# A change to a kernel

A Trainium2 kernel in raw Bass. Each change is traced through the code before it is run; then its result is given, and at the end why.

## The inputs

From the reference program:

~~~python
D_MODEL = 2048
BATCH = 1
SEQ = 512
DEPTH = 1
DEC_BATCH = 8
DEC_SEQ = 4
PAST_LEN = 4096
PAGE_SIZE = 128
N_META = 16
NORM_EPS = 1e-6
A_WIDTH = D_MODEL
A_HEAD = 64
A_HEADS = A_WIDTH // A_HEAD
DECAY_LORA = max(32, int(round(1.8 * D_MODEL ** 0.5 / 32)) * 32)
AAA_LORA = max(32, int(round(1.8 * D_MODEL ** 0.5 / 32)) * 32)
LNX_EPS = 64e-5
B_HEADS = 4
B_KDIM = D_MODEL // 2
B_VDIM = D_MODEL
B_HK = B_KDIM // B_HEADS
B_HV = B_VDIM // B_HEADS
GATE_LORA = 16
GATE_TAU = 16.0
CHUNK = 64
SHIFT_COLS = 3 * A_WIDTH + DECAY_LORA + AAA_LORA
SHIFT_SPLITS = (A_WIDTH, 2 * A_WIDTH, 3 * A_WIDTH, 3 * A_WIDTH + DECAY_LORA)
REST_SIZES = (A_WIDTH, B_KDIM, B_KDIM, B_VDIM, GATE_LORA, B_VDIM, D_MODEL, D_MODEL)
REST_SPLITS = tuple(int(i) for i in np.cumsum(REST_SIZES)[:-1])
N_COLS = SHIFT_COLS + sum(REST_SIZES)
kernel_name = "hybrid_rwkv7_gla_gated_decoder_step"
_drawn_inputs = setup_inputs
def setup_inputs(seed: int = 0) -> dict:
    key = jax.random.key(seed)
    ks = jax.random.split(key, 24)
    nrm = lambda k, s, sc: jax.random.normal(k, s, jnp.float32) * sc
    D = D_MODEL
    return {
        "x_prompt": nrm(ks[0], (BATCH, SEQ, D), 1.0),
        "x_sample": nrm(ks[1], (DEC_BATCH, DEC_SEQ, D), 1.0),
        "state_rwkv": nrm(ks[2], (DEPTH, DEC_BATCH, A_HEADS, A_HEAD, A_HEAD), 0.5),
        "state_shift": nrm(ks[3], (DEPTH, DEC_BATCH, SHIFT_COLS), 1.0),
        "state_gla": nrm(ks[4], (DEPTH, DEC_BATCH, B_HEADS, B_HK, B_HV), 1.0),
        "meta_tokens": nrm(ks[5], (N_META, D), 1.0),
        "norm_pre": 1.0 + nrm(ks[6], (DEPTH, D), 0.05),
        "w_in": nrm(ks[7], (DEPTH, D, N_COLS), D ** -0.5),
        "rwkv_mu": jax.random.uniform(ks[8], (DEPTH, SHIFT_COLS), jnp.float32, 0.0, 1.0),
        "rwkv_w0": jax.random.uniform(ks[9], (DEPTH, A_WIDTH), jnp.float32, -6.0, 0.0),
        "rwkv_w2": nrm(ks[10], (DEPTH, DECAY_LORA, A_WIDTH), DECAY_LORA ** -0.5),
        "rwkv_a0": nrm(ks[11], (DEPTH, A_WIDTH), 0.1),
        "rwkv_a2": nrm(ks[12], (DEPTH, AAA_LORA, A_WIDTH), AAA_LORA ** -0.5),
        "rwkv_k_k": 0.85 + nrm(ks[13], (DEPTH, A_WIDTH), 0.05),
        "rwkv_k_a": 1.0 + nrm(ks[14], (DEPTH, A_WIDTH), 0.05),
        "rwkv_r_k": nrm(ks[15], (DEPTH, A_HEADS, A_HEAD), 0.1),
        "rwkv_lnx_w": 1.0 + nrm(ks[16], (DEPTH, A_WIDTH), 0.05),
        "rwkv_lnx_b": nrm(ks[17], (DEPTH, A_WIDTH), 0.01),
        "gla_gk_w2": nrm(ks[18], (DEPTH, GATE_LORA, B_KDIM), GATE_LORA ** -0.5),
        "gla_gk_b": nrm(ks[19], (DEPTH, B_KDIM), 0.1),
        "gla_norm_w": 1.0 + nrm(ks[20], (DEPTH, B_HV), 0.05),
        "w_out": nrm(ks[21], (DEPTH, D, D), D ** -0.5),
        "norm_post": 1.0 + nrm(ks[22], (DEPTH, D), 0.05),
    }
def setup_inputs(seed=0):
    import zlib
    import numpy as np
    out = dict(_drawn_inputs(seed))
    spreads = {}
    factors = {'rwkv_lnx_b': 8.0}
    for name, (base, spread) in spreads.items():
        noise = np.random.default_rng([zlib.crc32(name.encode()), seed]).standard_normal(out[name].shape)
        drawn = base * np.exp(spread * noise) if base else spread * noise
        out[name] = __import__('jax').numpy.asarray(drawn.astype(out[name].dtype))
    for name, factor in factors.items():
        out[name] = (out[name] * factor).astype(out[name].dtype)
    return out
~~~

## The kernel

This version passes the check below. Parts that the changes do not touch are left out, as marked.

~~~python
from contextlib import ExitStack
from itertools import chain
import numpy as np
import concourse.bass as bass
from concourse import mybir
F32 = mybir.dt.float32
F32R = mybir.dt.float32r
I32 = mybir.dt.int32
ACT = mybir.ActivationFunctionType
ALU = mybir.AluOpType
MUL, ADD, SUB, MIN, MAX = ALU.mult, ALU.add, ALU.subtract, ALU.min, ALU.max
ds = bass.ds
P = 128
D = 2048
KT = D // P
META, SEQ, NSEQ, TS = 16, 512, 8, 4
# ... lines 17 to 19 left out
HALF = T // 2
C = 64
NC = 9
NF = 8
TAIL = TP - NF * C
LAST = T - NF * C
# ... lines 26 to 31 left out
BH, BK_, BV = 4, 256, 512
COL_ZA = SHIFT
COL_Q = COL_ZA + D
COL_K = COL_Q + D // 2
COL_V = COL_K + D // 2
COL_GLO = COL_V + D
COL_ZB = COL_GLO + GLORA
# ... lines 39 to 45 stand in the diff
class Signal:
    def __init__(self, ctx, nc, name, per=0):
        self.sem, self.name, self.per = ctx.enter_context(nc.semaphore(name)), name, per
        self.count = self.bias = 0
    def next(self, i):
        self.count += 1
        return self.at(i, self.count)
    def at(self, i, k):
        assert k + self.bias > 0, self.name
        return i * self.per + (k + self.bias)
# ... lines 56 to 59 left out
def build(nc, x_prompt, x_sample, state_rwkv, state_shift, state_gla, meta_tokens, norm_pre, w_in, rwkv_mu, rwkv_w0,
# ... lines 61 to 63 left out
    with ctx:
        def sb(name, shape, dt=F32):
            return ctx.enter_context(nc.sbuf_tensor(name, shape, dt))
        def sig(name, per=0):
            return Signal(ctx, nc, name, per)
        psum = ctx.enter_context(nc.psum_tensor("psum", [P, 8, 512], F32))
        bank = [psum[:, n, :] for n in range(8)]
# ... lines 71 to 75 left out
        ident = sb("ident", [P, P])
# ... lines 77 to 105 left out
        def bc(ap, n, axis=1):
            u = ap.unsqueeze(axis)
            shape = list(u.shape)
            shape[axis] = n
            return u.to_broadcast(shape)
        class Projection:
# ... lines 112 to 130 left out
            def split_lo(self, eng, i, mine, t, width=P, halves=(0, 1)):
                for half in halves:
                    eng.wait_ge(self.hi.sem, self.hi.at(i, 2 * t + half + 1))
                    ks = slice(half * KT // 2, (half + 1) * KT // 2)
                    self.lo.count = 2 * t + half
                    eng.tensor_tensor(w_lo[t % 2][:, ks, 0:width], raw[half][:, :, 0:width],
                                           w_hi[t % 2][:, ks, 0:width].bitcast(F32), SUB).then_inc(self.lo.sem, 1)
                    eng.wait_ge(self.lo.sem, self.lo.next(i))
            def steps(self, pe, i, t, width=P, first=0, tokens=HALF):
                for half in range(2):
                    cols = slice(first + half * tokens, first + (half + 1) * tokens)
                    for k in range(KT):
# ... lines 143 to 149 left out
                        mm = pe.matmul(out, lo, act_hi[:, k, cols], start=False, stop=(k == KT - 1))
# ... lines 151 to 166 left out
        a_pool, a_ones, a_eps = sig("a_pool"), sig("a_ident"), sig("a_eps")
        v_order, s_order = sig("a_vector"), sig("a_scalar")
        waited = sig("waited")
        rows_of = [P, P, P, P, LAST]
        with nc.Block() as block:
# ... lines 172 to 193 left out
            def _(pool):
# ... lines 195 to 213 left out
                for s in range(NSEQ):
# ... lines 215 to 217 left out
                    while at < (s + 1) * 48:
                        m = min((s + 1) * 48, (at // P + 1) * P) - at
                        src = state_shift[0, s, (at - s * 48) * P:(at - s * 48 + m) * P].rearrange("(j c) -> j c", c=P)
# ... lines 221 to 264 left out
            def _(dve):
# ... lines 266 to 282 left out
                def parameters():
# ... lines 284 to 293 left out
                    dve.tensor_scalar(derived[:, 32:48], params[:, K_A:K_A + 16], -1.0, 1.0, MUL, ADD).then_inc(mine.sem, 1)
# ... lines 295 to 311 left out
            def _(pe):
                pe.wait_ge(a_ones.sem, 1)
                for t in range(5):
                    n = rows_of[t]
                    pe.wait_ge(a_xs.sem, t + 1)
                    for g in range(4):
                        if t:
                            pe.wait_ge(a_lo.sem, 4 * (t - 1) + g + 1)
                        for k in range(4):
                            mm = pe.transpose(bank[g][:, k * P:k * P + n], x_in[t][0:n, (4 * g + k) * P:(4 * g + k + 1) * P],
                                              ident[0:n, 0:n])
                        mm.then_inc(a_tr.sem, 1)
                    if t == 1:
                        pe.wait_ge(load_c.sem, load_c.total)
                        for n in range(5):
# ... lines 327 to 329 left out
                            pe.transpose(bank[4 + n % 3][:, 0:w], prow[0:w, n, :], ident[0:w, 0:w]).then_inc(a_par.sem, 1)
        def shift_buffers(z):
            return z[:, 1 + TP:ZW].rearrange("p (s t) -> p s t", s=NSEQ)
        def to_shift_buffer(eng, i, mine, proj, t, z, n=P, halves=(0, 1)):
            proj.evacuated.count = 2 * t + halves[0]
            if 0 in halves:
                eng.wait_ge(proj.half.sem, proj.half.at(i, 2 * t + 1))
                nc.scalar.copy(z[0:n, 1:1 + HALF], bank[0][0:n, 0:HALF]).then_inc(proj.evacuated.sem, 1)
# ... lines 338 to 341 left out
            nc.scalar.copy(z[0:n, 1 + HALF:1 + TP], bank[1][0:n, 0:TP - HALF]).then_inc(mine.sem, 1)
            eng.wait_ge(mine.sem, mine.next(i))
            nc.scalar.copy(shift_buffers(z)[0:n, :, 1:], bank[1][0:n, TP - HALF:HALF].rearrange("p (s t) -> p s t", s=NSEQ)).then_inc(proj.evacuated.sem, 1)
            eng.wait_ge(proj.evacuated.sem, proj.evacuated.next(i))
        def token_shift(eng, i, mine, z, out, mu, n=P, done=None, scratch=None):
# ... lines 347 to 351 left out
            eng.scalar_tensor_tensor(out=out[0:n, 0:TP], in0=scratch[0:n, 0:TP], scalar=mu, in1=z[0:n, 1:1 + TP],
                                          op0=MUL, op1=ADD).then_inc(mine.sem, 1)
            eng.wait_ge(mine.sem, mine.next(i))
            signal = done or mine
            eng.scalar_tensor_tensor(out=seqs(out)[0:n], in0=seqs(scratch)[0:n], scalar=mu, in1=z5[0:n, :, 1:],
                                          op0=MUL, op1=ADD).then_inc(signal.sem, 1)
            eng.wait_ge(signal.sem, signal.next(i))
# ... lines 359 to 365 stand in the diff
            def _(pool):
                mine, i = g_order, 0
                for t in range(2):
# ... lines 369 to 380 left out
            def _(act):
                mine, i = s_order, 0
                pb.split_hi(act, 0, mine, 1, widths[1], landed=48)
                for half in range(2):
                    act.wait_ge(pb.half.sem, pb.half.at(i, half + 1))
                    nc.scalar.copy(gate_low[:, half * HALF:(half + 1) * HALF], bank[half][LORA:LORA + GLORA, 0:HALF]).then_inc(mine.sem, 1)
# ... lines 387 to 443 left out
        def own(name, per=0):
# ... lines 445 to 448 left out
        pd = Projection("d", 6)
# ... lines 450 to 455 left out
        v_order, s_order, g_order = own("c_vector", DCV), own("c_scalar", DCS), own("c_pool", DCG)
# ... lines 457 to 489 left out
        with nc.Block() as block:
            @block.sync
            def _(sp):
                sp.sem_inc(pc.lo.sem, 2)
                def load(i, t):
                    n = t % 12
                    first, step, n = ((COL_K, BK_, n), (COL_Q, BK_, n - 2), (COL_V, BV, n - 4), (COL_ZB, BV, n - 8))[
# ... lines 497 to 620 left out
            def _(act):
                act.sem_inc(pc.half.sem, 3)
                act.sem_inc(tail_root.sem, 1)
                activation, copy = nc.scalar.activation, nc.scalar.copy
                def evacuate(i, t, half):
# ... lines 626 to 629 left out
                    src, cols = bank[half][:, 0:HALF], slice(half * HALF, (half + 1) * HALF)
# ... lines 631 to 808 left out
            def _(dve):
                tt, stt = dve.tensor_tensor, dve.scalar_tensor_tensor
# ... lines 811 to 1030 left out
            def _(pe):
                pe.sem_inc(pc.evacuated.sem, 2)
                mm, tr = pe.matmul, pe.transpose
# ... lines 1034 to 1063 left out
                def head_of(i, last=False):
                    fill = chain(*(pc.steps(pe, i, t) for t in range(4, 12 if last else 16)), rwkv_tiles() if last else ())
                    def run(n):
                        for _ in range(n):
                            next(fill, None)
# ... lines 1069 to 1093 left out
                    def turn_v(n):
                        pe.wait_ge(pc.evacuated.sem, pc.evacuated.at(i, 2 * (4 + n) + 2))
                        pe.sem_inc(waited.sem, 1)
                        if n:
                            pe.wait_ge(v_rows_ready.sem, v_rows_ready.at(i, n))
                            pe.sem_inc(waited.sem, 1)
                        turn_rows(v_b[n % 2], v_turned)
# ... lines 1101 to 1234 left out
        ar.at = 2 * ZW
# ... lines 1236 to 1239 left out
        ar.at = early
        n_d, t_d, x2, t2, t_full, inv = (ar(NC, C) for _ in range(6))
        af = ar(NC, P)
        assert ar.at <= middle
        ar.at = early
# ... lines 1245 to 1247 left out
        ar.at = middle
        bonus, gate, y_t, tg, ob = (ar(T) for _ in range(5))
        a_r, b_k = ar(NC, P), ar(NC, P)
        gram = ar(NC, 2, P)
        state8_in = gram[:, 0:4].rearrange("p c h t -> p (c h t)").rearrange("p (s k) -> p s k", s=NSEQ)
        slots = gram.rearrange("p c h t -> p (c h) t")
        uv = ar(NC, P)
        causal = ar(2, P)
# ... lines 1256 to 1261 left out
        s8, s8_new = ar(NSEQ, C), ar(NSEQ, C)
# ... lines 1263 to 1268 left out
        v_order, s_order, g_order = sig("d_vector", DV), sig("d_scalar", DS), sig("d_pool", DG)
# ... lines 1270 to 1272 left out
        k_squared, square_sum, key_norm = sig("d_k_squared", 1), sig("d_square_sum", 1), sig("d_key_norm", 1)
        cum_ready, exps = sig("d_cum", 1), sig("d_exps", 3)
        rk_ready, rk_sum, bonus_done = sig("d_rk", 1), sig("d_rk_sum", 1), sig("d_bonus", 1)
# ... lines 1276 to 1284 stand in the diff
        map_done, gain_done, map_ready, gain_ready, r_ready = sig("d_map_done", 1), sig("d_gain_done", 1), sig("d_map", 1), sig("d_gain", 1), sig("d_r_seen", 1)
        y_state, y_ready, s_done, s_ready = sig("d_y_state", 1), sig("d_y_ready", 1), sig("d_s_done", NF), sig("d_s_ready", NF)
        uv8_ready = sig("d_uv8", 2)
# ... lines 1288 to 1305 left out
        def high_part(act, j):
            act.wait_ge(load_m[j // LAST_TURN].sem, 16)
            nc.scalar.copy(act_hi[:, j, :], act_lo[:, j, :].bitcast(F32)).then_inc(m_hi.sem, 1)
# ... lines 1309 to 1322 left out
        def chunked(ap):
            return ap[:, 0:NF * C].rearrange("p (c t) -> p c t", c=NF)
        LAST_TURN = NPAIR - 1
        CROSSED = 4
        CHUNK_ORDER = (4, 0, 5, 1, 6, 2, 7, 3, 8)
        def pair(b, c, n):
            at = 512 + (c - CROSSED) * C
            return psum[:, b:b + 2, :].rearrange("p b x -> p (b x)")[:, at:at + n * C]
# ... lines 1331 to 1337 stand in the diff
        with nc.Block() as block:
            @block.sync
            def _(sp):
# ... lines 1341 to 1349 left out
            def _(pool):
                def seed(eng, i, mine, t):
                    seeded.count = t if t < 6 else t - 3
                    first = (16, 0, 32)[t % 6] + t // 6
                    pool.tensor_copy(shift_buffers(z_[t % 2])[:, :, 0],
                                     shift_in[:, 0:384].rearrange("p (s j) -> p s j", j=48)[:, :, ds(i + first, 1)].rearrange(
# ... lines 1356 to 1377 left out
                pool.memset(causal, 1.0).then_inc(mine.sem, 1)
# ... lines 1379 to 1496 left out
            def _(act):
# ... lines 1498 to 1505 left out
                def turn_of(i, last=False):
# ... lines 1507 to 1541 left out
                    def tanh_gate_of(t, signal):
                        for half in range(2):
# ... lines 1544 to 1546 left out
                            if t == 5:
                                act.wait_ge(inv_b.sem, inv_b.at(i, 6))
                            signal.count = half if t == 3 else 2 * t + half
                            nc.scalar.activation(tg[:, half * HALF:(half + 1) * HALF], bank[half][:, 0:HALF], ACT.Tanh, scale=0.5).then_inc(signal.sem, 1)
# ... lines 1551 to 1561 stand in the diff
                    act.wait_ge(decays_ready.sem, decays_ready.at(i, 1))
                    act.wait_ge(a_rows_done.sem, a_rows_done.at(i, 1))
                    nc.scalar.copy(af[:, :, 0:C], pair(4, 0, NC).rearrange("p (c k) -> p c k", k=C)).then_inc(af_read.sem, 1)
                    act.wait_ge(af_read.sem, af_read.next(i))
                    act.wait_ge(from_v_done.sem, from_v_done.at(i, 1))
                    nc.scalar.copy(af[:, :, C:P], pair(2, 0, NC).rearrange("p (c k) -> p c k", k=C)).then_inc(af_read.sem, 1)
# ... lines 1568 to 1589 stand in the diff
                    nc.scalar.copy(p_t[0:C, 0], pq[:, :, 0:C]).then_inc(mine.sem, 1)
                    act.wait_ge(mine.sem, mine.next(i))
                    nc.scalar.copy(uv[0:C, :, 0:C], pq[:, :, C:P]).then_inc(p_ready.sem, 1)
# ... lines 1593 to 1596 left out
                    nc.scalar.copy(y_t[:, 0:NF * C], bank[7]).then_inc(mine.sem, 1)
                    act.wait_ge(mine.sem, mine.next(i))
                    nc.scalar.copy(y_t[:, NF * C:T], bank[6][:, C:C + LAST]).then_inc(y_ready.sem, 1)
# ... lines 1600 to 1611 left out
                    def states_out(n):
                        act.wait_ge(out_turned.sem, out_turned.at(i, n + 1))
                        w = 4 if n < 2 else 1
                        nc.scalar.copy(state_out[0:C, 4 * n:4 * n + w, :], bank[2 + n % 2][0:C, 0:w * P].rearrange("p (s k) -> p s k", s=w)).then_inc(out_read.sem, 1)
# ... lines 1616 to 1634 left out
            def _(dve):
# ... lines 1636 to 1642 left out
                def turn_of(i, last=False):
# ... lines 1644 to 1646 left out
                    tt, stt, ts = dve.tensor_tensor, dve.scalar_tensor_tensor, dve.tensor_scalar
                    col = lambda at: params[:, ds(i + at, 1)]
                    dve.wait_ge(low_read.sem, low_read.at(i, 1))
                    ts(lw, lw, 1.0, DECAY, ADD, MUL).then_inc(mine.sem, 1)
                    dve.wait_ge(mine.sem, mine.next(i))
                    dve.tensor_tensor_scan(cum, chunk_start[:, :], lw, 0.0, MUL, ADD).then_inc(mine.sem, 1)
                    dve.wait_ge(mine.sem, mine.next(i))
                    tt(exc, cum, lw, SUB).then_inc(cum_ready.sem, 1)
                    dve.wait_ge(cum_ready.sem, cum_ready.next(i))
                    dve.wait_ge(low_read.sem, low_read.at(i, 2))
                    ts(a_t, a_t, 1.0, 0.5, ADD, MUL).then_inc(mine.sem, 1)
# ... lines 1658 to 1669 left out
                    ts(sq, a_t, col(K_A), derived[:, ds(i + 32, 1)], MUL, ADD).then_inc(mine.sem, 1)
                    dve.wait_ge(mine.sem, mine.next(i))
                    tt(k_t, k_t, sq, MUL).then_inc(mine.sem, 1)
# ... lines 1673 to 1679 left out
                    tt(a_t, a_t, kk_t, MUL).then_inc(mine.sem, 1)
                    dve.wait_ge(mine.sem, mine.next(i))
                    for part, (x, e, out, sign) in enumerate(((kk_t, exc, a_r, -1.0), (r_t, e_t, a_r, 1.0), (a_t, cum, b_k, 1.0), (k_t, cum, b_k, 1.0))):
                        o = (part % 2) * C
                        stt(out=out[:, 0:NF, o:o + C], in0=chunked(x), scalar=sign, in1=chunked(e), op0=MUL, op1=MUL).then_inc(mine.sem, 1)
                        dve.wait_ge(mine.sem, mine.next(i))
                        signal = products if part == 3 else mine
                        stt(out=out[:, NF, o:o + LAST], in0=x[:, NF * C:T], scalar=sign, in1=e[:, NF * C:T], op0=MUL, op1=MUL).then_inc(signal.sem, 1)
                        dve.wait_ge(signal.sem, signal.next(i))
                    dve.wait_ge(rk_sum.sem, rk_sum.at(i, 1))
                    for half in range(2):
                        cols = slice(half * HALF, (half + 1) * HALF)
                        signal = bonus_done if half else mine
                        tt(bonus[:, cols], v_t[:, cols], bank[2 + half][:, 0:HALF], MUL).then_inc(signal.sem, 1)
                        dve.wait_ge(signal.sem, signal.next(i))
                    pd.split_lo(dve, i, mine, 4)
                    for half in range(2):
                        dve.wait_ge(tanh_gate.sem, tanh_gate.at(i, half + 1))
                        pd.evacuated.count = 6 + half
                        cols = slice(half * HALF, (half + 1) * HALF)
                        stt(out=gate[:, cols], in0=tg[:, cols], scalar=1.0, in1=bank[half][:, 0:HALF], op0=ADD, op1=MUL).then_inc(pd.evacuated.sem, 1)
# ... lines 1701 to 1710 stand in the diff
                    tt(t_full[:, 0:NF, :], pair(6, 0, NF).rearrange("p (c t) -> p c t", c=NF), bc(lower[:, 0, :], NF), MUL).then_inc(mine.sem, 1)
                    dve.wait_ge(mine.sem, mine.next(i))
                    tt(t_full[:, NF, :], pair(6, NF, 1), lower[:, 1, :], MUL).then_inc(mine.sem, 1)
                    dve.wait_ge(mine.sem, mine.next(i))
                    tt(t_d, t_full, bc(block16, NC), MUL).then_inc(mine.sem, 1)
                    dve.wait_ge(mine.sem, mine.next(i))
                    for h in range(2):
                        for cs, at in ((slice(0, CROSSED), 64 - 64 * h), (slice(CROSSED, NC), 64 * h)):
                            tt(n_d[at:at + 64, cs], gram[0:64, cs, h, 0:C], bc(block16[0:64], cs.stop - cs.start), MUL).then_inc(mine.sem, 1)
                            dve.wait_ge(mine.sem, mine.next(i))
                    for h in range(2):
                        tt(inv[64 * h:64 * h + 64, 0:CROSSED], gram[0:64, 0:CROSSED, h, 0:C], bc(block16[0:64], CROSSED), MUL).then_inc(mine.sem, 1)
                        dve.wait_ge(mine.sem, mine.next(i))
                    tt(inv[:, 0:CROSSED], inv[:, 0:CROSSED], bc(eye2, CROSSED), ADD).then_inc(mine.sem, 1)
                    dve.wait_ge(mine.sem, mine.next(i))
                    tt(inv[:, CROSSED:NC], n_d[:, CROSSED:NC], bc(eye2, NC - CROSSED), ADD).then_inc(inv_ready.sem, 1)
                    dve.wait_ge(inv_ready.sem, inv_ready.next(i))
                    dve.wait_ge(af_read.sem, af_read.at(i, 2))
                    tt(af[:, NF, C:P], af[:, NF, C:P], bank[5][:, 5 * C:6 * C], ADD).then_inc(af_ready.sem, 1)
# ... lines 1730 to 1762 stand in the diff
                    dve.tensor_copy(p_t[0:C, 1], pq[:, :, 0:C]).then_inc(mine.sem, 1)
                    dve.wait_ge(mine.sem, mine.next(i))
                    dve.tensor_copy(uv[0:C, :, C:P], pq[:, :, C:P]).then_inc(q_ready.sem, 1)
                    dve.wait_ge(q_ready.sem, q_ready.next(i))
                    dve.wait_ge(p_ready.sem, p_ready.at(i, 1))
                    ts(uv_tail, uv[:, NF, :], member[:, 0:1], None, MUL).then_inc(tail_ready.sem, 1)
# ... lines 1769 to 1771 left out
                    tt(m_t, maps[:, :, 0:C], bc(eye2, NC), ADD).then_inc(map_ready.sem, 1)
                    dve.wait_ge(map_ready.sem, map_ready.next(i))
                    dve.wait_ge(gain_done.sem, gain_done.at(i, 1))
                    tt(n_t, psum[:, 5:7, :].rearrange("p b x -> p (b x)")[:, 0:NC * C].rearrange("p (c t) -> p c t", c=NC),
                       decays[:, 0:NC].unsqueeze(2).to_broadcast([P, NC, C]), MUL).then_inc(gain_ready.sem, 1)
                    dve.wait_ge(gain_ready.sem, gain_ready.next(i))
                    tt(a_r[:, :, C:P], a_r[:, :, C:P], maps[:, :, C:P], ADD).then_inc(r_ready.sem, 1)
                    dve.wait_ge(r_ready.sem, r_ready.next(i))
                    dve.wait_ge(load_ob.sem, load_ob.at(i, 16))
                    def merge_gate(half):
                        dve.wait_ge(pd.evacuated.sem, pd.evacuated.at(i, 11 + half))
                        cols = slice(half * HALF, (half + 1) * HALF)
                        stt(out=ob[:, cols], in0=tg[:, cols], scalar=1.0, in1=ob[:, cols], op0=ADD, op1=MUL).then_inc(mine.sem, 1)
                        dve.wait_ge(mine.sem, mine.next(i))
                    merge_gate(0)
                    for c in range(1, NC):
                        dve.wait_ge(s_done.sem, s_done.at(i, c))
                        stt(out=states[:, c, :], in0=bank[2][:, 0:C], scalar=decays[:, c:c + 1], in1=n_t[:, c, :], op0=MUL, op1=ADD).then_inc(s_ready.sem, 1)
# ... lines 1790 to 1792 left out
                    for h in range(2):
                        tt(uv8[h], bc(uv[:, NF, 64 * h:64 * h + 64], NSEQ), member[:, 1:].unsqueeze(2).to_broadcast([P, NSEQ, C]), MUL).then_inc(uv8_ready.sem, 1)
                        dve.wait_ge(uv8_ready.sem, uv8_ready.next(i))
                    dve.wait_ge(s8_done.sem, s8_done.at(i, 1))
                    tt(s8_new, s8, bank[3].rearrange("p (s v) -> p s v", s=NSEQ), ADD).then_inc(mine.sem, 1)
                    dve.wait_ge(mine.sem, mine.next(i))
                    tt(s8_new, s8_new, decays[:, NC:NC + NSEQ].unsqueeze(2).to_broadcast([P, NSEQ, C]), MUL).then_inc(s8_next.sem, 1)
# ... lines 1800 to 1803 left out
                    for half in range(2):
                        cols = slice(half * HALF, (half + 1) * HALF)
                        signal = centred if half else mine
                        stt(out=y_t[:, cols], in0=bank[4 + half][:, 0:HALF], scalar=-1.0 / HEAD, in1=y_t[:, cols], op0=MUL, op1=ADD).then_inc(signal.sem, 1)
# ... lines 1808 to 1816 left out
                    tt(y_t, y_t, e_t, MUL).then_inc(mine.sem, 1)
                    dve.wait_ge(mine.sem, mine.next(i))
                    ts(y_t, y_t, col(LN_W), col(LN_B), MUL, ADD).then_inc(mine.sem, 1)
                    dve.wait_ge(mine.sem, mine.next(i))
                    tt(y_t, y_t, bonus, ADD).then_inc(mine.sem, 1)
                    dve.wait_ge(mine.sem, mine.next(i))
                    tt(y_t, y_t, gate, MUL).then_inc(mine.sem, 1)
                    dve.wait_ge(mine.sem, mine.next(i))
                    stt(out=y_t, in0=y_t, scalar=0.25, in1=ob, op0=MUL, op1=ADD).then_inc(merged.sem, 1)
# ... lines 1826 to 1834 left out
            def _(pe):
                def turn_of(i, last=False):
                    mm, tr = pe.matmul, pe.transpose
                    head = [slice(0, 64), slice(64, P)]
# ... lines 1839 to 1847 left out
                    def head_sums(x, b, signal):
                        for half in range(2):
                            m = mm(bank[b + half][:, 0:HALF], head_ones[:, :], x[:, half * HALF:(half + 1) * HALF], start=True, stop=True)
# ... lines 1851 to 1864 left out
                    if i == 0:
                        pe.wait_ge(masks.sem, masks.count)
                        pe.sem_inc(waited.sem, 1)
# ... lines 1868 to 1874 stand in the diff
                        for _ in range(n):
                            next(fill, None)
                    pe.wait_ge(products.sem, products.at(i, 1))
# ... lines 1878 to 1888 stand in the diff
                            m = tr(out[:, (c % 4) * P:(c % 4 + 1) * P], v_pad[:, c * C:(c + 2) * C], ident[:, :])
                        m.then_inc(v_turned.sem, 1)
                    def half_of(c, h, crossed):
                        return head[1 - h if crossed and c < CROSSED else h]
                    def each(b, left, right, signal=None, crossed=(1, 1), keep=False):
                        for c in CHUNK_ORDER:
                            for identity in ((False, True) if keep and c < CROSSED else (False,)):
                                for h in range(2):
                                    out = pair(b, c, 1)[half_of(c, h, crossed[1])]
                                    at = half_of(c, h, crossed[0])
                                    m = mm(out, eye2[at] if identity else left(c)[at], right(c)[at], start=not identity,
                                           stop=identity or not keep or c >= CROSSED)
# ... lines 1901 to 1921 stand in the diff
                    pe.sem_inc(waited.sem, 1)
                    for s in range(NSEQ):
                        for h in range(2):
                            m = mm(bank[5][head[h], 5 * C:6 * C], a8g[head[h], 1 + s, :], s8[head[h], s, :], start=(s == 0), stop=(s == NSEQ - 1),
                                   skip_group_check=True)
                    m.then_inc(a_rows_done.sem, 1)
                    pe.wait_ge(gram_read.sem, gram_read.at(i, 2))
                    pe.sem_inc(waited.sem, 1)
                    each(6, lambda c: a_r[:, c, 0:C], lambda c: b_k[:, c, 0:C], t_done, crossed=(0, 1))
# ... lines 1931 to 1971 stand in the diff
                    pe.sem_inc(waited.sem, 1)
# ... lines 1973 to 1979 stand in the diff
                        each(6, of(t_full), of(inv), crossed=(1, 0))
                        each(4, of(inv), lambda c: eye2, inv_mm, crossed=(1, 0))
                        run(4)
                        pe.wait_ge(inv_b.sem, inv_b.at(i, 6 + 2 * n))
                        pe.sem_inc(waited.sem, 1)
                        pe.wait_ge(inv_a.sem, inv_a.at(i, 4 + n))
                        pe.sem_inc(waited.sem, 1)
                        each(2, of(n_d), of(t2), inv_mm, crossed=(0, 1))
                        run(4)
                    pe.wait_ge(inv_b.sem, inv_b.at(i, 9))
                    pe.sem_inc(waited.sem, 1)
                    for c in range(NC):
                        for h in range(2):
                            m = mm(bank[2 + 3 * h + c // 4][0:C, c % 4 * P:(c % 4 + 1) * P], inv[half_of(c, h, 1), c, :], af[half_of(c, h, 1), c, :], start=True, stop=True)
                    m.then_inc(pq_done.sem, 1)
                    run(5)
# ... lines 1996 to 2061 left out
                    def turn_states(n):
                        for s in range(4 if n < 2 else 1):
                            src = s8_new[:, 4 * n + s, :] if n < 2 else states[:, NF, :]
# ... lines 2065 to 2086 left out
        squares, sums = ar(5, NPAIR), ar(5)
        v_order, s_order, a_order = sig("e_vector"), sig("e_scalar"), sig("e_scalar_loop", 6)
# ... lines 2089 to 2098 left out
        with nc.Block() as block:
# ... lines 2100 to 2114 left out
            def _(pool):
# ... lines 2116 to 2127 left out
                for t, n in token_rows:
# ... lines 2129 to 2132 left out
                    src = x_prompt[0, t * P:(t + 1) * P, :] if t < 4 else x_sample.rearrange("s t d -> (s t) d")
# ... lines 2134 to 2267 left out
~~~

## The check

Each version is built for the chip and then run in the instruction-level simulator with its race detector on. The run must end, and the outputs must be finite and agree with the reference within bounds. A version can fail by a data race, a semaphore race, a deadlock, NaN or inf, wrong values, a read of memory that it has not written, or a refusal by the build. The simulator fills memory that was never written with NaN and refuses most reads of bytes that still belong to an earlier tile. The race detector takes semaphore waits and drains, with what follows from them, as order. Queue order serves between TensorE's matmuls and transposes, except in the row-tile case below; on another engine it does not order a compute instruction's write after an earlier compute instruction's read, whatever the distance. It also counts as data races, when nothing orders them, two engines on one PSUM bank and 32-partition quadrant, reads included; two matmuls from different row tiles of one tiling mode into one bank and quadrant; and two Pool instructions in which different Q7 cores both read or both write the same 16 partitions, the cores being counted from each operand's start partition. A wait on an engine's compute instruction covers its earlier compute instructions. Most reads of SBUF or PSUM bytes last written under another tensor's name are refused, padding included.

## Change 1, to the kernel above

~~~diff
--- before.py
+++ after.py
@@ -39,7 +39,7 @@
 COL_GA = COL_ZB + D
 COL_GB = COL_GA + D
 ZW = 1 + TP + NSEQ * (TS + 1)
-DV, DS, DG = 55, 11, 5
+DV, DS, DG = 54, 10, 5
 DED = 2
 DCV, DCS, DCG = 66, 24, 3
 DECAY = -0.5 * float(np.exp(-0.5))
@@ -359,7 +359,7 @@
         ar = Arena()
         zb_ = [ar(ZW) for _ in range(2)]
         scratch = ar(T)
-        v_order, s_order, g_order = sig("b_vector"), sig("b_scalar"), sig("b_pool")
+        g_order = a_pool
         seeded, shifted, saved = sig("b_seeded"), sig("b_shifted"), sig("b_saved")
         with nc.Block() as block:
             @block.gpsimd
@@ -1276,9 +1276,9 @@
         products, tanh_gate = sig("d_products", 1), sig("d_tanh_gate", 2)
         decays_ready, a8_ready = sig("d_decays", 1), sig("d_a8", 1)
         gram_done, gram_read, v_turned, v_read = sig("d_gram_done", 3), sig("d_gram_read", 3), sig("d_v_turned", 3), sig("d_v_read", 3)
-        bk_turned, bk_read = sig("d_bk_turned", 1), sig("d_bk_read", 1)
+        bk_turned, bk8_read, bk_read = sig("d_bk_turned", 1), sig("d_bk8_read", 1), sig("d_bk_read", 1)
         s8_turned, s8_ready = sig("d_s8_turned", 1), sig("d_s8_ready", 1)
-        inv_mm, inv_a, inv_b, inv_ready = sig("d_inverse_products", 8), sig("d_inverse_scalar", 5), sig("d_inverse_vector", 9), sig("d_inverse_start", 1)
+        inv_mm, inv_a, inv_b, inv_ready = sig("d_inverse_products", 10), sig("d_inverse_scalar", 5), sig("d_inverse_vector", 9), sig("d_inverse_start", 1)
         t_done, a_rows_done, from_v_done = sig("d_t_done", 1), sig("d_a_rows_done", 1), sig("d_from_v_done", 1)
         af_read, af_ready = sig("d_af_read", 2), sig("d_af_ready", 1)
         pq_done, p_ready, q_ready, tail_ready = sig("d_pq_done", 1), sig("d_p_ready", 1), sig("d_q_ready", 1), sig("d_uv_tail", 1)
@@ -1331,7 +1331,7 @@
         MERGE_AT = 4
         def recount():
             for s in (v_order, s_order, g_order, seeded, shifted, saved, low_read, k_squared, key_norm, cum_ready, exps, rk_ready,
-                      bonus_done, products, tanh_gate, decays_ready, a8_ready, gram_read, v_read, bk_read, s8_ready, inv_a, inv_b,
+                      bonus_done, products, tanh_gate, decays_ready, a8_ready, gram_read, v_read, bk8_read, bk_read, s8_ready, inv_a, inv_b,
                       inv_ready, af_read, af_ready, p_ready, q_ready, tail_ready, map_ready, gain_ready, r_ready, y_ready, s_ready,
                       uv8_ready, s8_next, centred, squared, root, merged, out_read):
                 s.count = 0
@@ -1551,11 +1551,11 @@
                             act.wait_ge(signal.sem, signal.next(i))
                     tanh_gate_of(3, tanh_gate)
                     act.wait_ge(s8_turned.sem, s8_turned.at(i, 1))
-                    nc.scalar.copy(s8, bank[6].rearrange("p (s v) -> p s v", s=NSEQ)).then_inc(s8_ready.sem, 1)
+                    nc.scalar.copy(s8, bank[5].rearrange("p (s v) -> p s v", s=NSEQ)).then_inc(s8_ready.sem, 1)
                     act.wait_ge(s8_ready.sem, s8_ready.next(i))
                     for g in range(3):
                         act.wait_ge(v_turned.sem, v_turned.at(i, g + 1))
-                        cs, src = (slice(4 * g, 4 * g + 4), bank[4 + g]) if g < 2 else (slice(NF, NC), bank[4][:, 0:P])
+                        cs, src = (slice(4 * g, 4 * g + 4), bank[4 + g]) if g < 2 else (slice(NF, NC), bank[3][:, 0:P])
                         nc.scalar.copy(uv[C:P, cs, :], src[C:P].rearrange("p (c k) -> p c k", k=P)).then_inc(v_read.sem, 1)
                         act.wait_ge(v_read.sem, v_read.next(i))
                     pd.split_hi(act, i, mine, 5)
@@ -1568,22 +1568,21 @@
                     act.wait_ge(af_read.sem, af_read.next(i))
                     act.wait_ge(inv_ready.sem, inv_ready.at(i, 1))
                     act.wait_ge(bk_turned.sem, bk_turned.at(i, 1))
-                    for g in range(3):
+                    for g, b, signal in ((2, 4, bk8_read), (0, 2, mine), (1, 3, bk_read)):
                         n = 8 if g < 2 else 2
-                        signal = bk_read if g == 2 else mine
-                        nc.scalar.copy(slots[:, 8 * g:8 * g + n, 0:C], bank[2 + g][:, 0:n * C].rearrange("p (s k) -> p s k", k=C)).then_inc(signal.sem, 1)
+                        nc.scalar.copy(slots[:, 8 * g:8 * g + n, 0:C], bank[b][:, 0:n * C].rearrange("p (s k) -> p s k", k=C)).then_inc(signal.sem, 1)
                         act.wait_ge(signal.sem, signal.next(i))
                     def to_sbuf(out, b, signal):
                         nc.scalar.copy(out, pair(b, 0, NC).rearrange("p (c t) -> p c t", c=NC)).then_inc(signal.sem, 1)
                         act.wait_ge(signal.sem, signal.next(i))
-                    for n, out in enumerate((x2, n_d, x2)):
-                        act.wait_ge(inv_mm.sem, inv_mm.at(i, n + 1))
+                    for group, out in ((1, x2), (2, n_d), (4, x2)):
+                        act.wait_ge(inv_mm.sem, inv_mm.at(i, group))
                         to_sbuf(out, 6, inv_a)
                     tanh_gate_of(4, pd.evacuated)
                     if not last:
                         pd.split_hi(act, i, mine, 6)
                     for n in range(2):
-                        act.wait_ge(inv_mm.sem, inv_mm.at(i, 5 + 2 * n))
+                        act.wait_ge(inv_mm.sem, inv_mm.at(i, 7 + 2 * n))
                         to_sbuf(n_d, 4, inv_a)
                     act.wait_ge(pq_done.sem, pq_done.at(i, 1))
                     pq = psum[0:C, 2:5, :].rearrange("p b (s x) -> p (b s) x", x=P)[:, 0:NC]
@@ -1701,10 +1700,14 @@
                         dve.wait_ge(pd.evacuated.sem, pd.evacuated.next(i))
                     for g in range(3):
                         dve.wait_ge(gram_done.sem, gram_done.at(i, g + 1))
-                        cs, first, n = ((slice(0, 4), 2, 4), (slice(4, 8), 6, 4), (slice(NF, NC), 2, 1))[g]
+                        if g == 2:
+                            tt(gram[:, NF, :, :], bank[2][:, 0:2 * P].rearrange("p (h t) -> p h t", h=2), bc(causal[:, 1, :], 2), MUL).then_inc(gram_read.sem, 1)
+                            dve.wait_ge(gram_read.sem, gram_read.next(i))
+                            continue
+                        cs, first, n = ((slice(0, 4), 2, 4), (slice(4, 8), 6, 4))[g]
                         for h in range(2):
                             signal = gram_read if h else mine
-                            tt(gram[:, cs, h, :], bank[first + h][:, 0:n * P].rearrange("p (c t) -> p c t", c=n), bc(causal[:, g // 2, :], n), MUL).then_inc(signal.sem, 1)
+                            tt(gram[:, cs, h, :], bank[first + h][:, 0:n * P].rearrange("p (c t) -> p c t", c=n), bc(causal[:, 0, :], n), MUL).then_inc(signal.sem, 1)
                             dve.wait_ge(signal.sem, signal.next(i))
                     dve.wait_ge(decays_ready.sem, decays_ready.at(i, 1))
                     dve.wait_ge(t_done.sem, t_done.at(i, 1))
@@ -1730,33 +1733,36 @@
                     dve.wait_ge(af_ready.sem, af_ready.next(i))
                     tt(t_full, t_full, bc(eye2, NC), SUB).then_inc(mine.sem, 1)
                     dve.wait_ge(mine.sem, mine.next(i))
-                    pd.split_lo(dve, i, mine, 5)
                     def both(op, signal):
                         op(slice(0, NC), lambda b: pair(b, 0, NC).rearrange("p (c t) -> p c t", c=NC)).then_inc(signal.sem, 1)
                         dve.wait_ge(signal.sem, signal.next(i))
-                    for n in range(4):
-                        dve.wait_ge(inv_mm.sem, inv_mm.at(i, n + 1))
-                        if n < 2:
-                            both(lambda c, b: dve.tensor_copy((t2, t_d)[n][:, c, :], b(4)), inv_b)
-                        if n > 0:
-                            dve.tensor_copy(inv[:, 0:CROSSED], pair(2, 0, CROSSED).rearrange("p (c t) -> p c t", c=CROSSED)).then_inc(mine.sem, 1)
-                            dve.wait_ge(mine.sem, mine.next(i))
-                            tt(inv[:, CROSSED:NC], inv[:, CROSSED:NC], pair(2, CROSSED, NC - CROSSED).rearrange("p (c t) -> p c t", c=NC - CROSSED),
-                               ADD).then_inc(inv_b.sem, 1)
-                            dve.wait_ge(inv_b.sem, inv_b.next(i))
+                    def grown(group):
+                        dve.wait_ge(inv_mm.sem, inv_mm.at(i, group))
+                        dve.tensor_copy(inv[:, 0:CROSSED], pair(2, 0, CROSSED).rearrange("p (c t) -> p c t", c=CROSSED)).then_inc(mine.sem, 1)
+                        dve.wait_ge(mine.sem, mine.next(i))
+                        tt(inv[:, CROSSED:NC], inv[:, CROSSED:NC], pair(2, CROSSED, NC - CROSSED).rearrange("p (c t) -> p c t", c=NC - CROSSED),
+                           ADD).then_inc(inv_b.sem, 1)
+                        dve.wait_ge(inv_b.sem, inv_b.next(i))
+                    dve.wait_ge(inv_mm.sem, inv_mm.at(i, 1))
+                    both(lambda c, b: dve.tensor_copy(t2[:, c, :], b(4)), inv_b)
+                    pd.split_lo(dve, i, mine, 5, halves=(0,))
+                    dve.wait_ge(inv_mm.sem, inv_mm.at(i, 2))
+                    both(lambda c, b: dve.tensor_copy(t_d[:, c, :], b(4)), inv_b)
+                    grown(3)
+                    pd.split_lo(dve, i, mine, 5, halves=(1,))
+                    grown(5)
+                    grown(6)
                     for half in range(2):
                         dve.wait_ge(pd.evacuated.sem, pd.evacuated.at(i, 9 + half))
                         cols = slice(half * HALF, (half + 1) * HALF)
                         stt(out=gate[:, cols], in0=tg[:, cols], scalar=1.0, in1=gate[:, cols], op0=ADD, op1=MUL).then_inc(mine.sem, 1)
                         dve.wait_ge(mine.sem, mine.next(i))
-                    if not last:
-                        pd.split_lo(dve, i, mine, 6, halves=(0,))
                     for n in range(2):
-                        dve.wait_ge(inv_mm.sem, inv_mm.at(i, 5 + 2 * n))
+                        dve.wait_ge(inv_mm.sem, inv_mm.at(i, 7 + 2 * n))
                         both(lambda c, b: tt(t2[:, c, :], b(6), bc(eye2, NC), ADD), inv_b)
-                        if n == 0 and not last:
-                            pd.split_lo(dve, i, mine, 6, halves=(1,))
-                        dve.wait_ge(inv_mm.sem, inv_mm.at(i, 6 + 2 * n))
+                        if not last:
+                            pd.split_lo(dve, i, mine, 6, halves=(n,))
+                        dve.wait_ge(inv_mm.sem, inv_mm.at(i, 8 + 2 * n))
                         both(lambda c, b: tt(inv[:, c, :], inv[:, c, :], b(2), ADD), inv_b)
                     dve.wait_ge(pq_done.sem, pq_done.at(i, 1))
                     pq = psum[0:C, 5:8, :].rearrange("p b (s x) -> p (b s) x", x=P)[:, 0:NC]
@@ -1868,7 +1874,7 @@
                     pe.wait_ge(load_s8.sem, load_s8.at(i, 16 * NSEQ))
                     pe.sem_inc(waited.sem, 1)
                     for s in range(NSEQ):
-                        m = tr(bank[6][:, s * C:(s + 1) * C], state8_in[0:C, s, :], ident[0:C, 0:C])
+                        m = tr(bank[5][:, s * C:(s + 1) * C], state8_in[0:C, s, :], ident[0:C, 0:C])
                     m.then_inc(s8_turned.sem, 1)
                     fill = chain(*(pd.steps(pe, i, t) for t in ((4, 5) if last else (4, 5, 6, 7))))
                     def run(n):
@@ -1878,11 +1884,11 @@
                     pe.sem_inc(waited.sem, 1)
                     pe.wait_ge(bonus_done.sem, bonus_done.at(i, 1))
                     pe.sem_inc(waited.sem, 1)
-                    def grams(g, cs, first):
+                    def grams(g, cs, banks):
                         for c in cs:
                             for h in range(2):
-                                at = (c % 4) * P
-                                m = mm(bank[first + h][:, at:at + P], b_k[head[h], c, :], a_r[head[h], c, :], start=True, stop=True)
+                                at = (c % 4) * P if c < NF else h * P
+                                m = mm(bank[banks[h]][:, at:at + P], b_k[head[h], c, :], a_r[head[h], c, :], start=True, stop=True)
                         m.then_inc(gram_done.sem, 1)
                     def turn_v(cs, out):
                         for c in cs:
@@ -1901,21 +1907,18 @@
                         if signal:
                             m.then_inc(signal.sem, 1)
                     of = lambda x: (lambda c: x[:, c, :])
-                    grams(0, range(0, 4), 2)
+                    grams(0, range(0, 4), (2, 3))
+                    grams(1, range(4, 8), (6, 7))
                     turn_v(range(0, 4), bank[4])
                     pe.wait_ge(s8_ready.sem, s8_ready.at(i, 1))
                     pe.sem_inc(waited.sem, 1)
-                    grams(1, range(4, 8), 6)
                     turn_v(range(4, 8), bank[5])
-                    run(7)
+                    run(9)
                     pe.wait_ge(gram_read.sem, gram_read.at(i, 1))
                     pe.sem_inc(waited.sem, 1)
-                    grams(2, range(NF, NC), 2)
-                    pe.wait_ge(v_read.sem, v_read.at(i, 1))
-                    pe.sem_inc(waited.sem, 1)
-                    turn_v(range(NF, NC), bank[4])
-                    run(2)
-                    pe.wait_ge(v_read.sem, v_read.at(i, 3))
+                    turn_v(range(NF, NC), bank[3])
+                    grams(2, range(NF, NC), (2, 2))
+                    pe.wait_ge(v_read.sem, v_read.at(i, 2))
                     pe.sem_inc(waited.sem, 1)
                     each(4, lambda c: a_r[:, c, 0:C], lambda c: eye2, crossed=(0, 1))
                     pe.wait_ge(a8_ready.sem, a8_ready.at(i, 1))
@@ -1931,41 +1934,48 @@
                     run(3)
                     pe.wait_ge(gram_read.sem, gram_read.at(i, 3))
                     pe.sem_inc(waited.sem, 1)
+                    pe.wait_ge(v_read.sem, v_read.at(i, 3))
+                    pe.sem_inc(waited.sem, 1)
                     for c in CHUNK_ORDER:
                         for h in range(2):
                             m = mm(pair(2, c, 1)[half_of(c, h, 1)], gram[C:P, c, h, 0:C],
                                    uv[C:P, c, 64 * h:64 * h + 64], start=True, stop=True)
                     m.then_inc(from_v_done.sem, 1)
+                    pe.wait_ge(af_read.sem, af_read.at(i, 1))
+                    pe.sem_inc(waited.sem, 1)
+                    tr(bank[4][:, 0:P], b_k[:, NF, :], ident[:, :])
                     run(6)
                     pe.wait_ge(af_read.sem, af_read.at(i, 2))
                     pe.sem_inc(waited.sem, 1)
-                    for c in range(NC):
+                    for c in range(NF):
                         m = tr(bank[2 + c // 4][:, c % 4 * P:(c % 4 + 1) * P], b_k[:, c, :], ident[:, :])
                     m.then_inc(bk_turned.sem, 1)
                     pe.wait_ge(inv_ready.sem, inv_ready.at(i, 1))
                     pe.sem_inc(waited.sem, 1)
                     each(6, of(t_d), of(n_d), crossed=(1, 0))
-                    run(2)
+                    pe.wait_ge(bk8_read.sem, bk8_read.at(i, 1))
+                    pe.sem_inc(waited.sem, 1)
+                    pe.wait_ge(af_ready.sem, af_ready.at(i, 1))
+                    pe.sem_inc(waited.sem, 1)
+                    each(4, of(n_d), of(t_d), inv_mm, crossed=(1, 0))
+                    run(4)
+                    pe.wait_ge(inv_a.sem, inv_a.at(i, 1))
+                    pe.sem_inc(waited.sem, 1)
+                    pe.wait_ge(inv_b.sem, inv_b.at(i, 1))
+                    pe.sem_inc(waited.sem, 1)
                     pe.wait_ge(bk_read.sem, bk_read.at(i, 1))
                     pe.sem_inc(waited.sem, 1)
-                    pe.wait_ge(af_ready.sem, af_ready.at(i, 1))
-                    pe.sem_inc(waited.sem, 1)
-                    each(4, of(n_d), of(t_d), inv_mm, crossed=(1, 0))
-                    run(3)
-                    pe.wait_ge(inv_a.sem, inv_a.at(i, 1))
-                    pe.sem_inc(waited.sem, 1)
-                    pe.wait_ge(inv_b.sem, inv_b.at(i, 1))
-                    pe.sem_inc(waited.sem, 1)
                     each(6, of(t2), of(x2), crossed=(0, 1))
-                    each(4, of(x2), of(t2), crossed=(0, 1))
-                    run(2)
+                    each(4, of(x2), of(t2), inv_mm, crossed=(0, 1))
                     each(2, of(t2), of(inv), inv_mm, crossed=(0, 1), keep=True)
-                    run(2)
+                    run(4)
                     pe.wait_ge(inv_a.sem, inv_a.at(i, 2))
                     pe.sem_inc(waited.sem, 1)
+                    pe.wait_ge(inv_b.sem, inv_b.at(i, 2))
+                    pe.sem_inc(waited.sem, 1)
+                    each(6, of(n_d), of(t_d), inv_mm, crossed=(1, 0))
                     pe.wait_ge(inv_b.sem, inv_b.at(i, 3))
                     pe.sem_inc(waited.sem, 1)
-                    each(6, of(n_d), of(t_d), crossed=(1, 0))
                     each(2, of(t_d), of(inv), inv_mm, crossed=(1, 0), keep=True)
                     run(4)
                     pe.wait_ge(inv_a.sem, inv_a.at(i, 3))
@@ -1973,7 +1983,7 @@
                     pe.wait_ge(inv_b.sem, inv_b.at(i, 4))
                     pe.sem_inc(waited.sem, 1)
                     each(2, of(x2), of(inv), inv_mm, crossed=(0, 1), keep=True)
-                    run(3)
+                    run(4)
                     for n in range(2):
                         pe.wait_ge(inv_b.sem, inv_b.at(i, 5 + 2 * n))
                         pe.sem_inc(waited.sem, 1)
~~~

### Trace

1. The hunks, in order.
 - `DV, DS, DG`: 55, 11, 5 become 54, 10, 5.
 - Block b: `g_order = a_pool`, and `v_order` and `s_order` stay the objects of block a.
 - `bk8_read` is new and enters `recount`; `inv_mm` goes from 8 to 10 per turn.
 - ACT: `s8` is read from bank 5; the third V turn from bank 3; the b_k copies run in order banks 4, 2, 3; `inv_mm` wait values are renumbered.
 - DVE: gram group 2 is one read of `bank[2][:, 0:2*P]`; the inverse loop becomes `grown(...)`; `split_lo` of tiles 5 and 6 moves.
 - PE: s8 transposes go to bank 5; `grams` takes a bank tuple, with `(2, 2)` for chunk 8; chunk 8 of V goes to bank 3; chunk 8 of b_k goes to bank 4 early; the inverse products get new waits and signals.

2. Order constants. On DVE, gram group 2 had one `mine` increment (h = 0) and one `gram_read`; now it has only `gram_read`. The old inverse loop did `mine` once for each of n = 1, 2, 3; `grown(3)`, `grown(5)`, `grown(6)` do it three times. Net -1, which is 54. On ACT the three b_k copies used `mine`, `mine`, `bk_read`; now `bk8_read`, `mine`, `bk_read`. Net -1, which is 10. Both constants agree.

3. Block b's reuse of block a's signals. `mine.next(0)` continues from the Python count. That is right if every block-a increment was counted, with the same engine owning each signal. The block-a lines that would show it are mostly left out, so this stays open without a finding.

4. `inv_mm` numbering. PE signals in order: `each(4, of(n_d), of(t_d), ...)` 1; `each(4, of(x2), of(t2), ...)` 2; `each(2, of(t2), of(inv), ...)` 3; `each(6, of(n_d), of(t_d), ...)` 4; `each(2, of(t_d), ...)` 5; `each(2, of(x2), ...)` 6; loop trip 0 gives 7 and 8, trip 1 gives 9 and 10. Ten in all. ACT waits 1, 2, 4, then 7 and 9. DVE waits 1, 2, 3, 5, 6, then 7, 8, 9, 10. All match their producers.

5. `inv_b`: t2 copy 1, t_d copy 2, three `grown` calls 3 to 5, loop 6 to 9. PE waits 1 before reading t2, 2 before reading the new t_d, 3 and 4 before the next growths, then 5, 6, 7, 8, 9. `inv_a` runs 1 to 5 likewise. These close.

6. Overwrites in the inverse section. `pair(b, c, n)` puts chunks 0 to 3 in bank b, columns 256 to 511, and chunks 4 to 8 in bank b+1, columns 0 to 319.
 - The second `pair(6)` write waits `inv_a` 1, after ACT's x2 read. The third waits `inv_a` 2, after ACT's n_d read.
 - The second `pair(4)` write follows `inv_b` 1. The loop's follows `inv_b` 5, past the t_d read at 2.
 - ACT's n_d write at group 2 follows PE's group-1 reads; its x2 write at group 4 follows group 2.
 - `each(2, of(t2), ...)` follows `bk_read` 1, after both copies from banks 2 and 3.
 No unordered access is seen here.

7. Chunk 8 of b_k: `tr(bank[4][:, 0:P], b_k[:, NF, :], ident[:, :])` is issued after `af_read` 1, so ACT's read of `pair(4)` is over. DVE's later read is `bank[5][:, 5 * C:6 * C]`, another bank. ACT's copy waits `bk_turned`, signalled by a later PE transpose. `each(4, ...)` then waits `bk8_read` and `af_ready`. Closed.

8. Chunk 8 of V in bank 3: `gram_read` 1 is signalled by the h = 1 read of group 0, with its h = 0 read of bank 2 waited before it. Thus banks 2 and 3 are free of DVE. ACT reads bank 3 after `v_turned` 3, while `grams(2, ...)` writes only bank 2. The from-V products wait `v_read` 3 and `gram_read` 3. `each(4, ...)` waits `v_read` 2, covering banks 4 and 5. Closed.

9. s8 in bank 5: ACT's `s8_ready` precedes `turn_v(range(4, 8), bank[5])`. `grams(1, ..., (6, 7))` no longer shares a bank with s8. Bank 5's previous user before the transposes lies in left-out lines, so that edge is not decided here.

10. Is `grams(2, range(NF, NC), (2, 2))` legal between its own two matmuls? With c = 8 the lines give `at = h * P`:
 - h = 0: `mm(bank[2][:, 0:128], b_k[0:64, 8, :], a_r[0:64, 8, :], ...)`;
 - h = 1: `mm(bank[2][:, 128:256], b_k[64:128, 8, :], a_r[64:128, 8, :], ...)`.
 The stationary operand has 64 partitions and 128 columns, so each writes all 128 partitions, that is all four quadrants of bank 2. The operands start at partitions 0 and 64, so the row tiles differ within one tiling mode. The columns are disjoint, but the Trainium skill's PSUM page makes the collision a matter of bank and quadrant, not address. It records that two TensorE writes from different row tiles of one tiling mode into one bank and quadrant raise `PSUM_COLLISION`, and leaves the synchronisation to software.

11. Does anything order those two? They are consecutive trips of `for h in range(2)`, with no wait between, and only the last gets `gram_done`. Queue order does not serve across row tiles under the check. The replaced call used `bank[first + h]`, banks 2 and 3, one row tile per bank. `grams(0, ...)` with `(2, 3)` and `grams(1, ...)` with `(6, 7)` still keep that separation.

12. Is the same pattern present elsewhere, which would refute the reading? In `each`, crossing `(0, 1)` sends row half h to output half 1-h in bank b for c < 4, and h to h in bank b+1. Crossing `(1, 0)` sends row half 1-h to output half h in bank b, the same pairing. So no quadrant of a bank gets two row tiles. The `pq` products use `bank[2 + 3 * h + ...]`, separate banks. The from-V products all start at partition 64. The code is arranged around this rule, and chunk 8's grams alone break it. The suspicion holds.

13. Legality of the DVE read `bank[2][:, 0:2*P]` against `bc(causal[:, 1, :], 2)`: shapes are [128, 2, 128], with one PSUM input and one SBUF mask. Fine. Order with PE is by `gram_done` 3.

14. Possible stall: `split_lo(..., 5, halves=(1,))` now follows `grown(3)`, which needs PE's group 3, while PE runs 9 + 3 + 6 + 4 fill steps before that group. If those steps reached the second half of tile 5's low weights, PE and DVE would wait on each other. How much work one `next(fill)` covers is in left-out lines of `steps`. This stays undecided, and it comes later in the turn than step 10.

15. Weighing: the fault in step 10 lies on every schedule, in the first turn, ahead of the inverse section where the uncertain stall would appear. Counts, signals and the other bank reuses close where their lines are printed. The forecast is a data race: two matmuls of row tiles 0 and 64 both into bank 2, all quadrants, with nothing ordering them.

Verdict before the run: it fails with a data race (chance of passing: 5 in 100).

### Result

The version failed with a data race.

~~~text
PsumBankConflict: PSUM bank conflict (core 0): PE WRITE(psum) and the earlier PE WRITE(psum) both use PSUM bank 2, partitions 0-31, and nothing orders them: the earlier instruction is PE instruction #6194 and engine PE is only synchronized with PE instructions through #6149. PSUM collision: two Tensor Engine matmuls from different row tiles (stationary operands at SBUF partitions 0 and 64, tiling mode 64x128) write the same PSUM bank quadrant (partitions 0-127 and 0-127) without ordering. The PE array runs different row tiles of one tiling mode concurrently; on trn2 this is NRT error 1004 (PSUM_COLLISION) at 4 or more fp32 columns per matmul and silently wrong sums at 1-2 columns.
Prior Instruction I-16964 :  PE Matmult out=[dt.float32@psum_set+1024:[[4096, 128], [1, 128]]] in=[dt.float32@arena_set+10642:[[21897, 64], [1, 128]], dt.float32@arena_set+11794:[[21897, 64], [1, 128]]] start_tensor_calc=True stop_tensor_calc=True tile_size=(64, 128) tile_position=(0, 0) 
Current Instruction I-16965 :  PE Matmult out=[dt.float32@psum_set+1152:[[4096, 128], [1, 128]]] in=[dt.float32@arena_set+1412050:[[21897, 64], [1, 128]], dt.float32@arena_set+1413202:[[21897, 64], [1, 128]]] start_tensor_calc=True stop_tensor_calc=True tile_size=(64, 128) tile_position=(64, 0)  update:S[d_gram_done]++1
~~~

## Trying a fix

Step 10 found this fault: instructions I-16964 and I-16965 are `grams(2, range(NF, NC), (2, 2))`, row tiles 0 and 64 on bank 2. Each row tile needs its own bank; bank 3 serves the second once chunk 8 of V moves to bank 4 behind `v_read`.

~~~diff
--- before.py
+++ after.py
@@ -1556,5 +1556,5 @@
                     for g in range(3):
                         act.wait_ge(v_turned.sem, v_turned.at(i, g + 1))
-                        cs, src = (slice(4 * g, 4 * g + 4), bank[4 + g]) if g < 2 else (slice(NF, NC), bank[3][:, 0:P])
+                        cs, src = (slice(4 * g, 4 * g + 4), bank[4 + g]) if g < 2 else (slice(NF, NC), bank[4][:, 0:P])
                         nc.scalar.copy(uv[C:P, cs, :], src[C:P].rearrange("p (c k) -> p c k", k=P)).then_inc(v_read.sem, 1)
                         act.wait_ge(v_read.sem, v_read.next(i))
@@ -1702,5 +1702,5 @@
                         dve.wait_ge(gram_done.sem, gram_done.at(i, g + 1))
                         if g == 2:
-                            tt(gram[:, NF, :, :], bank[2][:, 0:2 * P].rearrange("p (h t) -> p h t", h=2), bc(causal[:, 1, :], 2), MUL).then_inc(gram_read.sem, 1)
+                            tt(gram[:, NF, :, :], psum[:, 2:4, 0:P], bc(causal[:, 1, :], 2), MUL).then_inc(gram_read.sem, 1)
                             dve.wait_ge(gram_read.sem, gram_read.next(i))
                             continue
@@ -1888,5 +1888,5 @@
                         for c in cs:
                             for h in range(2):
-                                at = (c % 4) * P if c < NF else h * P
+                                at = (c % 4) * P
                                 m = mm(bank[banks[h]][:, at:at + P], b_k[head[h], c, :], a_r[head[h], c, :], start=True, stop=True)
                         m.then_inc(gram_done.sem, 1)
@@ -1917,7 +1917,9 @@
                     pe.wait_ge(gram_read.sem, gram_read.at(i, 1))
                     pe.sem_inc(waited.sem, 1)
-                    turn_v(range(NF, NC), bank[3])
-                    grams(2, range(NF, NC), (2, 2))
-                    pe.wait_ge(v_read.sem, v_read.at(i, 2))
+                    grams(2, range(NF, NC), (2, 3))
+                    pe.wait_ge(v_read.sem, v_read.at(i, 1))
+                    pe.sem_inc(waited.sem, 1)
+                    turn_v(range(NF, NC), bank[4])
+                    pe.wait_ge(v_read.sem, v_read.at(i, 3))
                     pe.sem_inc(waited.sem, 1)
                     each(4, lambda c: a_r[:, c, 0:C], lambda c: eye2, crossed=(0, 1))
~~~

Banks 2 and 3 each take one row tile, after `gram_read` 1. V's chunk 8 enters bank 4 after `v_read` 1, and `each(4, ...)` waits for `v_read` 3, so ACT has left that bank. DVE still reads chunk 8 in one instruction, so `DV` stays 54 and no signal is added. What remains is the reuse of bank 5 by s8 across turns and the moved `split_lo` calls, which rest on left-out lines. A pass is likelier than not. Chance of passing: 80 in 100.

The patched version passed the check.

The run confirms separate banks for chunk 8's two row tiles, with V's chunk 8 in bank 4; it was not run on a chip. "Each row tile needs its own bank" is too strict: a semaphore wait between the products would also order them. The patch cures the fault but gives up V's place in bank 3: `each(4, ...)` now waits for ACT's third V copy. The later wait for `v_read` 3 is redundant.

## Why change 1 failed

The deciding rule is on the Trainium skill's PSUM page: two TensorE writes from different row tiles of one tiling mode must not meet in one bank and quadrant unordered, and disjoint columns do not help. Before the change `bank[first + h]` gave each row tile a bank of its own.

A chip would be harmed: the page records error 1004 for such writes at 4 or more fp32 columns, and these have 128.

The trace in hindsight. Steps 10 and 11 decided it and hold. Recounted: `DV` 54 and `DS` 10, for the failing and the patched version alike, ten `inv_mm` signals, nine `inv_b`, and 9 + 3 + 6 + 4 = 22 fill steps before group 3.

Steps 3, 9 and 14 left doubts that rested on left-out lines. The patched version keeps `g_order = a_pool`, the s8 transposes in bank 5 and the placement of `split_lo` after `grown(3)`, so its pass settles all three for the simulator, step 14's possible stall included.

To carry over. When a change packs the products of two 64-partition halves into one PSUM bank, check each operand's start partition: different row tiles of one tiling mode, such as 0 and 64, that write the same bank and quadrant with no semaphore wait or drain between them to order them collide even in disjoint columns, and TensorE queue order does not separate them.
